# A change to a kernel

A Trainium2 kernel in raw Bass. Each change is traced through the code before it is run; then its result is given, and at the end why.

## The inputs

From the reference program:

~~~python
D_MODEL = 1024
BATCH = 1
SEQ = 256
DEPTH = 2
HEAD_DIM = 64
ROT_DIM = HEAD_DIM // 4
ROPE_THETA = 500000.0
NORM_EPS = 1e-6
Q_BLOCK = 128
D_FF = 2816
NEG_INF = -1e30
A_GROUPS = 4
A_CHUNK = 128
A_WIDTH = A_GROUPS * HEAD_DIM
B_HEADS = 12
B_KV_HEADS = 3
B_WIDTH = B_HEADS * HEAD_DIM
B_KV_WIDTH = B_KV_HEADS * HEAD_DIM
CMP_LEN = 32
CMP_STRIDE = 16
CMP_HIDDEN = 256
SLC_BLOCK = 64
SLC_TOPN = 8
WINDOW = 512
N_BRANCH = 3
FORCE_SCORE = 1e4
C_HEADS = 8
C_WIDTH = C_HEADS * HEAD_DIM
IDX_HEADS = 4
IDX_DIM = 32
IDX_ROT = IDX_DIM // 4
DSA_TOPK = 256
D_HEADS = 8
D_WIDTH = D_HEADS * HEAD_DIM
MOBA_BLOCK = 256
MOBA_TOPK = 3
EVEN_SPLITS = (2 * A_WIDTH, B_WIDTH) + (B_KV_WIDTH,) * 6 + (B_HEADS * N_BRANCH,)
ODD_SPLITS = (C_WIDTH, HEAD_DIM, HEAD_DIM, IDX_HEADS * IDX_DIM, IDX_DIM, IDX_HEADS, D_WIDTH, D_WIDTH, D_WIDTH)
EVEN_IN = sum(EVEN_SPLITS)
ODD_IN = sum(ODD_SPLITS)
MIX_OUT = A_WIDTH + B_WIDTH
N_EVEN = (DEPTH + 1) // 2
N_ODD = DEPTH // 2
DEPTH_2 = 1
def setup_inputs(seed=0):
    out = dict(first_inputs(seed))
    for name, value in second_inputs(seed + 1).items():
        if name != "x":
            out[name + "_2"] = value
    return out
def setup_inputs(seed=0):
    import zlib
    import numpy as np
    out = dict(_drawn_inputs(seed))
    spreads = {}
    factors = {'ev_cmp_pos_k': 4.312,
     'g_mix_2': 3.409,
     'w1_2': 3.445,
     'w2_2': 3.109,
     'a0_2': 3.999,
     'k_k_2': 62.1,
     'k_a_2': 2.902,
     'lnx_g_2': 58.16,
     'lnx_b_2': 40.218,
     'b_rgate_2': 34.49,
     'b_igate_2': 18.587,
     'g_ffn_2': 2.749,
     'b_rg_2': 6.04,
     'b_re_2': 27.786,
     'g_final_2': 28.014,
     'conv_b_2': 7.695,
     'b_ada_f_2': 3.105}
    for name, (base, spread) in spreads.items():
        noise = np.random.default_rng([zlib.crc32(name.encode()), seed]).standard_normal(out[name].shape)
        drawn = base * np.exp(spread * noise) if base else spread * noise
        out[name] = jnp.asarray(drawn.astype(out[name].dtype))
    for name, factor in factors.items():
        out[name] = (out[name] * factor).astype(out[name].dtype)
    return out
~~~

## The kernel

This version passes the check below. Parts that the changes do not touch are left out, as marked.

~~~python
from contextlib import ExitStack
import numpy as np
import concourse.bass as bass
from concourse import mybir
ALU = mybir.AluOpType
ACT = mybir.ActivationFunctionType
F32 = mybir.dt.float32
F32R = mybir.dt.float32r
I32 = mybir.dt.int32
U32 = mybir.dt.uint32
AX = mybir.AxisListType
P = 128
T = 256
D = 1024
NEG = -1e30
# ... lines 16 to 20 left out
NAR = 29984
# ... lines 22 to 102 left out
    def wait_ge(self, sem, value):
        if self.seen.get(id(sem), 0) < value:
            self.seen[id(sem)] = value
            self.eng.wait_ge(sem, value)
    def up(self, sem):
        self.count[id(sem)] = self.count.get(id(sem), 0) + 1
        self.last = (sem, self.count[id(sem)])
        return sem, 1
    def own(self):
        if self.last is not None:
            self.wait_ge(*self.last)
# ... lines 114 to 121 left out
    place, before, user, cyc = [], [], {}, 0
# ... lines 123 to 132 left out
def build(nc, W, S, K, XI, POS, OUT):
    with ExitStack() as ctx:
# ... lines 135 to 139 left out
        WE = W[rows.index(("moea", 0)):len(rows)].rearrange("(e x) p n -> e x p n", x=3)
# ... lines 141 to 143 left out
        with ExitStack() as c2:
            c2.enter_context(nc.sbuf_tensor("CGAP", [P, COFF["sgu_wT"][0]], F32))
# ... lines 146 to 148 left out
            c2.enter_context(nc.sbuf_tensor("KGAP", [P, NCOL + KOFF["madd0"][0] - COFF["sgu_wT"][0] - 4096 - 1024 - 512], F32))
# ... lines 150 to 152 left out
        SQ = sb("SQ", [P, 8, T])
# ... lines 154 to 157 left out
        acc = sb("acc", [P, 2, 256])
        with ExitStack() as c2:
            AR = c2.enter_context(nc.sbuf_tensor("AR", [P, NAR], F32))
        with ExitStack() as c2:
# ... lines 162 to 166 left out
            c2.enter_context(nc.sbuf_tensor("WGAP", [P, NAR - 8192 - SRING * 4096], F32))
            WH = c2.enter_context(nc.sbuf_tensor("WH", [P, SRING, SLOT], F32R))
            WL = c2.enter_context(nc.sbuf_tensor("WL", [P, SRING, SLOT], F32R))
        with ExitStack() as c2:
            c2.enter_context(nc.sbuf_tensor("OGAP", [P, 5120], F32))
            OH = c2.enter_context(nc.sbuf_tensor("OH", [P, 8, T], F32R))
            OL = c2.enter_context(nc.sbuf_tensor("OL", [P, 8, T], F32R))
        with ExitStack() as c2:
            EH1 = c2.enter_context(nc.sbuf_tensor("EH1", [P, SLOT], F32R))
            EL1 = c2.enter_context(nc.sbuf_tensor("EL1", [P, SLOT], F32R))
            c2.enter_context(nc.sbuf_tensor("EGAP", [P, NAR - SRING * 4096 - 4096], F32))
            XS = c2.enter_context(nc.sbuf_tensor("XS", [P, 4, 2, 1024], F32R))
            EH0, EH2, EL2, EH3, EL3, EL0 = [c2.enter_context(nc.sbuf_tensor(n, [P, SLOT], F32R)) for n in ("EH0", "EH2", "EL2", "EH3", "EL3", "EL0")]
        with ExitStack() as c2:
            c2.enter_context(nc.sbuf_tensor("MGAP", [P, NAR - 640], F32))
            MK = c2.enter_context(nc.sbuf_tensor("MK", [P, 640], F32R))
        EH, EL = (EH0, EH1, EH2, EH3), (EL0, EL1, EL2, EL3)
        ps = ctx.enter_context(nc.psum_tensor("ps", [P, 8, 512], F32))
        d_pos, d_x, d_cons, d_cols, d_mats, d_out = signals("d_pos d_x d_cons d_cols d_mats d_out")
        d_ring = signals("d_ring0 d_ring1 d_ring2 d_ring3")
        (v_own,) = signals("v_own")
        a_wh, v_wl, p_raw = signals("a_wh v_wl p_raw")
        a_sq, p_ss, a_rms, v_xn, a_hh, v_hl, v_eps = signals("a_sq p_ss a_rms v_xn a_hh v_hl v_eps")
        v_sq, v_rs, v_gu = signals("v_sq v_rs v_gu")
        p_gu, a_silu, v_mul, a_ah, v_al, p_dn, p_res, v_x = signals("p_gu a_silu v_mul a_ah v_al p_dn p_res v_x")
        v_ada, p_ada, v_mod, a_tab, v_tab = signals("v_ada p_ada v_mod a_tab v_tab")
        p_pt, v_z, a_z, p_hT, a_hT, v_hT = signals("p_pt v_z a_z p_hT a_hT v_hT")
        a_mk, p_s, v_nm, a_e, p_t, a_pt, v_pt, p_o, v_o, v_fin = signals("a_mk p_s v_nm a_e p_t a_pt v_pt p_o v_o v_fin")
        p_ot, a_oh, v_ol, p_pr = signals("p_ot a_oh v_ol p_pr")
        g_kv, g_ms, p_kt, a_kt, v_kt, a_uv = signals("g_kv g_ms p_kt a_kt v_kt a_uv")
        a_hid, p_hid, p_kc, p_vb = signals("a_hid p_hid p_kc p_vb")
        p_sg, v_sg, a_gate, p_cs, v_cm, a_ce, v_cp = signals("p_sg v_sg a_gate p_cs v_cm a_ce v_cp")
        p_ct, a_ct, p_co, v_co = signals("p_ct a_ct p_co v_co")
        v_rope2, p_ix, v_ix = signals("v_rope2 p_ix v_ix")
# ... lines 201 to 207 left out
        (v_ev,) = signals("v_ev")
# ... lines 209 to 212 left out
        def C(n, a=None, b=None):
            o, w = COFF[n]
            a, b = (0, w) if a is None else (a, b)
            return cols[:, o + a:o + b]
        def KC(n, a=None, b=None):
            o, w = KOFF[n]
            a, b = (0, w) if a is None else (a, b)
            return cons[:, o + a:o + b]
        ident = KC("ident")
# ... lines 222 to 229 left out
        RB = NAR - SRING * 4096
        def carve(*segs):
            segs = [list(x) for x in segs]
            def get(n):
                for sg_ in segs:
                    if sg_[1] - sg_[0] >= n:
                        sg_[0] += n
                        return AR[:, sg_[0] - n:sg_[0]]
                raise AssertionError((n, segs))
            return get
# ... lines 240 to 394 left out
        RC = small[:, 492:494]
# ... lines 396 to 404 left out
        def act_late_norm(act, q, tag, x, gain, before=(), between=(), columns=False):
# ... lines 406 to 431 left out
        def dve_late_norm(v, q, tag, before=(), between=(), columns=False):
# ... lines 433 to 581 left out
        def dve_tables(v, q):
# ... lines 583 to 610 left out
            v.tensor_scalar(kk_, kk_, -1.0, float(np.pi / 2), ALU.mult, ALU.add).then_inc(*q.up(v_tab))
# ... lines 612 to 637 left out
            v.tensor_scalar(sp[:, 6], sp[:, 5], -8.0, None, ALU.mult).then_inc(*q.up(v_tab))
# ... lines 639 to 656 stand in the diff
                        q.wait_ge(v_hl, 4 * SPLIT_NORM["nm_0" if tag == "evin" else "nm_1"] + k // 2 + 1)
                        c = slice((k % 4) * 512, (k % 4) * 512 + w)
# ... lines 659 to 685 stand in the diff
            return [Z[:, th, c0 + 128 * p:c0 + 128 * p + 128] for th in range(2) for p in range(n)]
        def twice(Z, c0, n, w=64):
            return [Z[:, th, c0 + w * h:c0 + w * h + w] for h in range(n) for th in range(2)]
        def pe_heads(pe, q, blocks, g0, banks, rows=128):
            for i in range(0, len(blocks), 4):
                g, b = g0 + i // 4, banks[(i // 4) % 2]
                if i >= 8:
                    copied(q, g - 2)
                for w, z in enumerate(blocks[i:i + 4]):
                    hd_ = z.shape[-1]
                    for r in range(0, rows, hd_):
                        o = ps[r:r + hd_, b, w * 128:(w + 1) * 128]
                        m = pe.matmul(o, z, ident, start=True, stop=True) if r else pe.transpose(o, z, ident)
                m.then_inc(*q.up(p_hT))
        def copy_heads(eng, q, dst, n, g0, banks, parity, rows=128):
            for i in range(0, n, 4):
                g, b = g0 + i // 4, banks[(i // 4) % 2]
                if g % 2 != parity:
                    continue
                q.wait_ge(p_hT, g + 1)
                o = dst[:, i:min(i + 4, n), :]
                s = ps[0:rows, b, 0:128 * min(4, n - i)].rearrange("d (h t) -> d h t", t=128)
                if parity:
                    eng.tensor_copy(o, s).then_inc(*q.up(v_hT))
                else:
                    eng.activation(o, s, ACT.Copy).then_inc(*q.up(a_hT))
        def dve_rope(v, q, Z, c0, nh, hd, half, tmp, done):
            zv = Z[:, :, c0:c0 + nh * hd].rearrange("p a (h d) -> p a h d", d=hd)
            x1, x2 = zv[:, :, :, 0:half], zv[:, :, :, half:2 * half]
            step = 8 // half
            sh = [P, 2, nh, half]
            co = cosT.rearrange("p (a f s) -> p a f s", a=2, s=step)[:, :, :, 0].unsqueeze(2).broadcast_to(sh)
            sn = sinT.rearrange("p (a f s) -> p a f s", a=2, s=step)[:, :, :, 0].unsqueeze(2).broadcast_to(sh)
            n = 2 * nh * half
            t1 = tmp[:, 0:n].rearrange("p (a h f) -> p a h f", a=2, h=nh)
            t2 = tmp[:, n:2 * n].rearrange("p (a h f) -> p a h f", a=2, h=nh)
            q.wait_ge(a_tab, 3)
            q.own()
            v.tensor_tensor(t1, x1, sn, ALU.mult).then_inc(*q.up(v_own))
            v.tensor_tensor(t2, x2, sn, ALU.mult).then_inc(*q.up(v_own))
            q.own()
            v.tensor_tensor(x1, x1, co, ALU.mult).then_inc(*q.up(v_own))
            v.tensor_tensor(x2, x2, co, ALU.mult).then_inc(*q.up(v_own))
            q.own()
            v.tensor_tensor(x1, x1, t2, ALU.subtract).then_inc(*q.up(v_own))
            v.tensor_tensor(x2, x2, t1, ALU.add).then_inc(*q.up(done))
        SB = SQ[:, :, :].rearrange("p (a b) t -> p a (b t)", a=2)
        stats = small[:, 200:344].rearrange("p (i n) -> p i n", n=12)
        mkI, mkC, mkS = MK[:, 0:128], MK[:, 128:256], MK[:, 256:640]
        def act_masks(act, q):
            act.activation(mkI, ident, ACT.Copy).then_inc(*q.up(a_mk))
            act.activation(mkC, KC("madd0"), ACT.Copy).then_inc(*q.up(a_mk))
# ... lines 738 to 745 left out
        def pe_scores(pe, q, items, i, i0, first):
            br, th, heads, qT, kT, V, mask = items[i]
            nk = 128 * (th + 1)
# ... lines 749 to 760 left out
        def dve_scores(v, q, items, i, i0):
            nk = 128 * (items[i][1] + 1)
# ... lines 763 to 768 left out
        def act_exp(act, q, items, i, i0, ch0):
            nk = 128 * (items[i][1] + 1)
# ... lines 771 to 777 left out
        def pe_turn(pe, q, items, i, i0, s0):
            th = items[i][1]
            nk = 128 * (th + 1)
            sbv = SB[:, i % 2, 0:4 * nk].rearrange("p (h k) -> p h k", h=4)
            blk = item_blocks(th)
# ... lines 783 to 807 left out
        def pe_outs(pe, q, items, i, i0, s0, PT):
            br, th, heads, qT, kT, V, mask = items[i]
            blk = item_blocks(th)
# ... lines 811 to 827 left out
        def pe_attention(pe, q, items, i0, s0, PT, first, side=iter(())):
# ... lines 829 to 837 left out
        def act_attention(act, q, items, i0, ch0, PT, side=iter(())):
# ... lines 839 to 845 left out
        def dve_attention(v, q, items, i0, ch0, PT, finish, side=iter(())):
            n = len(items)
            for i in range(-1, n + 1):
                if i + 1 < n:
                    dve_scores(v, q, items, i + 1, i0)
                if 0 <= i < n:
                    dve_turn(v, q, items, i, i0, ch0, PT)
                next(side, None)
                if i >= 1:
                    dve_outs(v, q, items, i - 1, i0, finish)
                next(side, None)
# ... lines 857 to 866 left out
        def act_proj_out(act, q, s):
            for n in range(4):
                oh, ol, x = o_parts(n)
                q.wait_ge(p_ot, 4 * s + n + 1)
                act.activation(oh, x, ACT.Copy).then_inc(*q.up(a_oh))
# ... lines 872 to 889 left out
        def dve_proj_add(v, q, tag, g):
# ... lines 891 to 897 left out
            else:
                xv = XT[:, 2 * g:2 * g + 2, :].rearrange("p a t -> p (a t)")
# ... lines 900 to 921 stand in the diff
        ctmp = eTmp[:, 0:512].rearrange("p (h d) -> p h d", h=8)
        otmp = get(256).rearrange("p (h d) -> p h d", h=4)
        vS = uv[:, :, 256:512]
# ... lines 925 to 929 left out
        def causal_of(mixer):
            def causal(q, th):
                q.wait_ge(a_mk, 2 * mixer + 2)
                return mkC, 128 * th
            return causal
# ... lines 935 to 941 stand in the diff
                q.wait_ge(a_hid, 2)
                for c in range(2):
                    m = pe.transpose(ps[:, (7, 5)[w], 45 * c:45 * c + 45], hidt[0:45, w, c * 128:(c + 1) * 128], ident[0:45, 0:45])
                m.then_inc(*q.up(p_hid))
            yield
            q.wait_ge(v_ev, 6)
# ... lines 948 to 951 left out
            yield
            q.wait_ge(v_ev, 8)
            for g in range(3):
# ... lines 955 to 960 stand in the diff
                    m = pe.matmul(ps[:, (7, 5)[a], g * 64:(g + 1) * 64], sw[:, g, :], vS[:, a, g * 64:(g + 1) * 64], start=True, stop=True)
                m.then_inc(*q.up(p_sg))
                yield
# ... lines 964 to 986 left out
        def act_even_side(act, q):
            for _ in range(5):
                yield
            for a in range(2):
                pv = pc[:, a, :, 0:15]
# ... lines 992 to 1000 left out
        def dve_even_side(v, q):
# ... lines 1002 to 1027 left out
            def before(a):
                pv = pc[:, a, :, 0:15]
# ... lines 1030 to 1036 left out
            def behind(a):
                pv = pc[:, a, :, 0:15]
                q.wait_ge(a_ce, a + 1)
                v.tensor_reduce(cst[:, 1, a, :], pv, AX.X, ALU.add).then_inc(*q.up(v_own))
# ... lines 1041 to 1043 left out
                q.wait_ge(a_gate, 1)
                v.tensor_tensor(cst[:, 1, a, :], cst[:, 1, a, :], gv[:, a, :, 0], ALU.mult).then_inc(*q.up(v_own))
                q.own()
                v.tensor_tensor(pv, pv, KC("cm01", 15 * a, 15 * a + 15).unsqueeze(1).broadcast_to([P, 12, 15]), ALU.mult).then_inc(*q.up(v_cp))
# ... lines 1048 to 1055 left out
            for a in range(2):
                for n, (h0, h1) in enumerate(((0, 8), (8, 12))):
                    q.wait_ge(p_co, 2 * a + n + 1)
                    q.own()
                    v.tensor_tensor(ctmp[:, 0:h1 - h0, :], ps[:, 7, 0:64 * (h1 - h0)].rearrange("p (h d) -> p h d", d=64),
                                    cst[:, 1, a, h0:h1].unsqueeze(2).broadcast_to([P, h1 - h0, 64]), ALU.mult).then_inc(*q.up(v_co))
                    q.own()
                    v.tensor_tensor(Ob[:, a, h0:h1], Ob[:, a, h0:h1], ctmp[:, 0:h1 - h0, :], ALU.add).then_inc(*q.up(v_own))
                    q.own()
# ... lines 1065 to 1086 stand in the diff
                for lp in range(16):
                    i = order.index((tag, lp // 8))
                    q.wait_ge(*ring_at(i))
                    m = pe.matmul(ps[0:45, 4 + w, 0:256], blk[:, w, lp].rearrange("p h n -> p (h n)"),
# ... lines 1091 to 1146 stand in the diff
                                       op0=ALU.mult, op1=ALU.add, accum_out=ssq[:, a:a + 1]).then_inc(*q.up(v_own))
            q.own()
            v.tensor_scalar(ssq, ssq, 1.0 / 256, 1e-6, ALU.mult, ALU.add).then_inc(*q.up(v_ev))
            q.wait_ge(a_uv, 2)
# ... lines 1151 to 1154 left out
            v.tensor_tensor(sw, sw, KC("triT").unsqueeze(1).broadcast_to([P, 4, 128]), ALU.mult).then_inc(*q.up(v_ev))
            def finish(v, q, item, o, r):
                br, th, heads = item[0], item[1], item[2]
                v.tensor_tensor(r, r, gv[:, th, heads[0]:heads[0] + 4, 1 + br], ALU.mult).then_inc(*q.up(v_own))
                q.own()
                z = Ob[:, th, heads[0]:heads[0] + 4, :]
                if br == 0:
                    v.tensor_tensor(z, o, r.unsqueeze(2).broadcast_to([P, 4, 64]), ALU.mult).then_inc(*q.up(v_o))
                else:
                    v.tensor_tensor(otmp, o, r.unsqueeze(2).broadcast_to([P, 4, 64]), ALU.mult).then_inc(*q.up(v_o))
# ... lines 1165 to 1167 left out
            def every_other():
                while True:
                    next(steps, None)
                    yield
                    yield
# ... lines 1173 to 1202 stand in the diff
        Oh = oO.rearrange("p a (h d) -> p a h d", d=64)
        def index_view(x, th):
            return x[:, 0:128] if th == 0 else x[:, 128:384]
# ... lines 1206 to 1211 stand in the diff
        odd_items = []
        for br in (1, 0):
            for th in range(2):
                for g in range(2):
# ... lines 1216 to 1270 stand in the diff
                rh = rl[:, 0:4 * nk].rearrange("p (b h n) -> p h b n", b=2, h=2)
# ... lines 1272 to 1278 stand in the diff
                    q.own()
# ... lines 1280 to 1306 stand in the diff
        XB = XG[:, 0:4 * (T + 3)].rearrange("p (c t) -> p c t", c=4)
        GB = XG[:, 4 * (T + 3):8 * T + 12].rearrange("p (c t) -> p c t", c=4)
        SG = get(16 * T).rearrange("p (c t) -> p c t", c=16)
        get = carve((0, 4096), (4096 + 36 * T + 12, NAR))
# ... lines 1311 to 1375 left out
        def act_win2(act, q):
            n0 = at[("win2", 0)]
            for g in range(18):
                pv = ps[:, g % 4, :].rearrange("p (c t) -> p c t", c=2)
# ... lines 1380 to 1390 left out
        def dve_win2(v, q):
            n0 = at[("win2", 0)]
            for g in range(18):
                pv = ps[:, g % 4, :].rearrange("p (c t) -> p c t", c=2)
# ... lines 1395 to 1826 left out
        get = carve((8192, RB))
# ... lines 1828 to 1841 left out
        PB = get(128).rearrange("p (a n) -> p a n", a=4)
# ... lines 1843 to 1867 left out
        base, end = PB[:, 2, :], PB[:, 3, :]
# ... lines 1869 to 2206 left out
        def sync_experts(sp_, q):
            row0 = rows.index(("moea", 0))
            n0 = order.index(("moea", 0))
            for u in range(PASSES):
# ... lines 2211 to 2213 left out
                for x in range(2):
                    n = n0 + 2 * u + x
                    q.wait_ge(*slot_read(n - RING))
                    src = W[row0 + 3 * u + x] if u < N_EXP else WE[bass.ds(e, 1), x]
                    sp_.dma_start(ring[:, n % RING, :], src).then_inc(d_ring[n % RING], 16)
                for d in ([] if u < 2 else [u - 2] if u < PASSES - 1 else [u - 2, u - 1, u]):
# ... lines 2220 to 2225 left out
                    src = W[row0 + 3 * d + 2] if d < N_EXP else WE[bass.ds(e, 1), 2]
                    sp_.dma_start(MD[:, d % 2, :], src).then_inc(d_md[d % 2], 16)
        def xr(tag):
            return lambda i: (v_x, XRES[tag] + i + 1)
# ... lines 2230 to 2234 left out
        def tensor_program(pe):
# ... lines 2236 to 2242 stand in the diff
            pe_units(pe, q, "f2_0", lambda b: [xr("evout")(b - 4)], lambda b: [(v_ol, b + 1)])
# ... lines 2244 to 2250 stand in the diff
            pe_units(pe, q, "f2_1", lambda b: [xr("odout")(b - 4)], lambda b: [(v_ol, 4 + b + 1)])
# ... lines 2252 to 2259 left out
        def scalar_program(act):
# ... lines 2261 to 2264 left out
            act_late_norm(act, q, "f1_0", lambda i: (d_x, 16), C("n1_0"), before=(0, 1), between=(2,))
# ... lines 2266 to 2272 stand in the diff
            act_proj_out(act, q, 0)
            act_split(act, q, 44, 45, 46, 47, 48, 49)
            act_late_norm(act, q, "f2_0", xr("evout"), C("n2_0"))
            act_units(act, q, "f2_0")
# ... lines 2277 to 2283 stand in the diff
            act_proj_out(act, q, 1)
            act_split(act, q, 124, 125, 126, 127, 128, 129)
            act_late_norm(act, q, "f2_1", xr("odout"), C("n2_1"))
            act_units(act, q, "f2_1")
            act_two_norms(act, q, xr("f2_1"))
# ... lines 2289 to 2300 left out
        def vector_program(v):
            q = Line(v)
            v.memset(epsc, 1e-6).then_inc(*q.up(v_eps))
            for i in range(4):
                dve_late_low(v, q, "f1_0", C("n1_0"), i)
            dve_late_norm(v, q, "f1_0", before=(0, 1), between=(2,))
            dve_split(v, q, 3, 4)
            dve_units(v, q, "f1_0", dve_tables)
# ... lines 2309 to 2315 stand in the diff
            dve_split(v, q, 44, 45, 46, 47)
# ... lines 2317 to 2323 left out
            dve_residual(v, q, "f2_0", ("f1_1", C("n1_1")))
            dve_late_norm(v, q, "f1_1", between=tail("f2_0"))
# ... lines 2326 to 2333 stand in the diff
            for g in range(4):
# ... lines 2335 to 2373 left out
        def sync_program(sp_):
# ... lines 2375 to 2383 left out
            for n in range(4):
                q.wait_ge(v_xn, 4 * NORMED["final"] + n + 1)
                sp_.dma_start(OUT[:, 2 * n:2 * n + 2, :], SQ[:, 2 * n:2 * n + 2, :]).then_inc(d_out, 16)
# ... lines 2387 to 2393 left out
def pack_weights(i):
# ... lines 2395 to 2410 left out
        units(f"f2_{l}", i["ffn2_w_gate"][l], i["ffn2_w_up"][l], i["ffn2_w_down"][l])
# ... lines 2412 to 2425 stand in the diff
            for a in range(2):
# ... lines 2427 to 2443 left out
    W = np.empty((len(rows), P, SLOT), np.float32)
# ... lines 2445 to 2508 left out
~~~

## The check

Each version is built for the chip and then run in the instruction-level simulator with its race detector on. The run must end, and the outputs must be finite and agree with the reference within bounds. A version can fail by a data race, a semaphore race, a deadlock, NaN or inf, wrong values, a read of memory that it has not written, or a refusal by the build. The simulator fills memory that was never written with NaN and refuses most reads of bytes that still belong to an earlier tile. The race detector takes semaphore waits and drains, with what follows from them, as order. Queue order serves between TensorE's matmuls and transposes, except in the row-tile case below; on another engine it does not order a compute instruction's write after an earlier compute instruction's read, whatever the distance. It also counts as data races, when nothing orders them, two engines on one PSUM bank and 32-partition quadrant, reads included; two matmuls from different row tiles of one tiling mode into one bank and quadrant; and two Pool instructions in which different Q7 cores both read or both write the same 16 partitions, the cores being counted from each operand's start partition. A wait on an engine's compute instruction covers its earlier compute instructions. Most reads of SBUF or PSUM bytes last written under another tensor's name are refused, padding included.

## Change 1, to the kernel above

~~~diff
--- before.py
+++ after.py
@@ -639,18 +639,18 @@
         def act_softplus(act, q):
             q.wait_ge(v_tab, 2)
             act.activation(sp[:, 2], sp[:, 1], ACT.Exp, scale=-1.0).then_inc(*q.up(a_tab))
-        def pe_proj_tok(pe, q, tag, ncol, bank):
+        def pe_proj_tok(pe, q, tag, ncol, bank, side):
             t0 = 10 * (tag == "odin")
             for g in range(5):
                 w = min(512, ncol - 512 * g)
                 for th in range(2):
                     t = 2 * g + th
-                    b = t % 8
-                    if t < 8:
+                    b = t % 4
+                    if t < 4:
                         for x in bank(b):
                             q.wait_ge(*x)
                     else:
-                        q.wait_ge((v_z, a_z)[th], t0 // 2 + 1)
+                        q.wait_ge((v_z, a_z)[th], t0 // 2 + t // 2 - 1)
                     for k in range(8):
                         n = at[(tag, g, k // 4)]
                         q.wait_ge(v_wl, n + 1)
@@ -659,27 +659,30 @@
                         ts_ = slice(th * 128, th * 128 + 128)
                         m = mm3(pe, ps[:, b, 0:w], HH[:, k, ts_], HL[:, k, ts_], hi(n)[:, c], lo(n)[:, c], k == 0, k == 7)
                     m.then_inc(*q.up(p_pt))
+                    next(side, None)
                 if g == 0:
                     pe_late_norm(pe, q, "nm_0" if tag == "evin" else "nm_1", columns=True)
-        def act_proj_tok(act, q, tag, ncol, Z):
+        def act_proj_tok(act, q, tag, ncol, Z, side):
             n0 = at[(tag, 0, 0)]
             for g in range(5):
                 w = min(512, ncol - 512 * g)
                 act_split(act, q, *{0: (n0 + 5, n0 + 6), 1: (n0 + 7, n0 + 8), 2: (n0 + 9,)}.get(g, ()))
                 q.wait_ge(p_pt, 10 * (tag == "odin") + 2 * g + 2)
                 q.wait_ge(v_rs, LATE["nm_0" if tag == "evin" else "nm_1"] + 1)
-                act.activation(Z[:, 1, 512 * g:512 * g + w], ps[:, (2 * g + 1) % 8, 0:w], ACT.Copy, scale=RC[:, 1:2]).then_inc(*q.up(a_z))
-        def dve_proj_tok(v, q, tag, ncol, Z):
+                act.activation(Z[:, 1, 512 * g:512 * g + w], ps[:, (2 * g + 1) % 4, 0:w], ACT.Copy, scale=RC[:, 1:2]).then_inc(*q.up(a_z))
+                next(side, None)
+        def dve_proj_tok(v, q, tag, ncol, Z, side):
             n0 = at[(tag, 0, 0)]
             for g in range(5):
                 w = min(512, ncol - 512 * g)
                 q.wait_ge(p_pt, 10 * (tag == "odin") + 2 * g + 1)
                 q.own()
-                v.tensor_scalar(Z[:, 0, 512 * g:512 * g + w], ps[:, (2 * g) % 8, 0:w], RC[:, 0:1], None, ALU.mult).then_inc(*q.up(v_z))
+                v.tensor_scalar(Z[:, 0, 512 * g:512 * g + w], ps[:, (2 * g) % 4, 0:w], RC[:, 0:1], None, ALU.mult).then_inc(*q.up(v_z))
                 dve_split(v, q, *{0: (n0 + 5, n0 + 6), 1: (n0 + 7, n0 + 8), 2: (n0 + 9,)}.get(g, ()))
-        def z_done(q, stage):
-            q.wait_ge(v_z, 5 * stage + 5)
-            q.wait_ge(a_z, 5 * stage + 5)
+                next(side, None)
+        def z_done(q, stage, n=5):
+            q.wait_ge(v_z, 5 * stage + n)
+            q.wait_ge(a_z, 5 * stage + n)
         def copied(q, g):
             q.wait_ge(*((v_hT, (g + 1) // 2) if g % 2 else (a_hT, g // 2 + 1)))
         def pairs(Z, c0, n):
@@ -900,22 +903,24 @@
                 v.tensor_tensor(xv, ps[:, 4 + g, :], xv, ALU.add).then_inc(*q.up(v_x))
         get = carve((4096, RB))
         eZ = get(2 * 2468).rearrange("p (a n) -> p a n", a=2)
-        get = carve((0, 2048), (RB, NAR - 640), (2048, 4096))
+        kct = [AR[:, o:o + T] for o in [RB + 18432 + i * T for i in range(5)] + [RB + 9728]]
+        get = carve((RB, RB + 4096))
+        blk = get(2 * 16 * 45).rearrange("p (w l h n) -> p w l h n", w=2, l=16, h=3)
+        QN = AR[:, RB + 8192:RB + 9728].rearrange("p (n t) -> p n t", n=12)
+        get = carve((RB + 9984, RB + 14336), (RB + 18432, NAR - 640))
+        eQT = get(1536).rearrange("p (n t) -> p n t", n=12)
+        eKT = get(1536).rearrange("p (n t) -> p n t", n=12)
+        eTmp = AR[:, RB + 18432:RB + 19008]
+        kv2 = SQ[:, 0:6, :].rearrange("p k t -> p (k t)").rearrange("p (a w h c d) -> p a w h c d", a=2, w=2, h=3, c=2)
+        get = carve((0, 4096), (RB + 4096, RB + 8192), (RB + 14336, RB + 18432))
         eO = get(2 * 1024).rearrange("p (a n) -> p a n", a=2)
-        QN = get(1536).rearrange("p (n t) -> p n t", n=12)
-        kv2 = get(2 * 2 * 192 * 2).rearrange("p (a w h c d) -> p a w h c d", a=2, w=2, h=3, c=2)
-        kct = get(2 * 3 * T).rearrange("p (w h t) -> p w h t", w=2, h=3)
-        blk = get(2 * 16 * 45).rearrange("p (w l h n) -> p w l h n", w=2, l=16, h=3)
         uv = get(2 * 512).rearrange("p (a n) -> p a n", a=2)
-        eTmp = get(2 * 576)
         hd = get(2 * 3 * 128).rearrange("p (c g r n) -> p c g r n", c=2, g=3, r=4)
         VB = get(3 * 256).rearrange("p (g r d) -> p g r d", g=3, r=4)
         pc = get(2 * 12 * 32).rearrange("p (a h n) -> p a h n", a=2, h=12)
         hid = get(2 * 2 * 45).rearrange("p (w c n) -> p w c n", w=2, c=2)
         hidt = get(2 * 256).rearrange("p (w n) -> p w n", w=2)
         KCB = get(96)[:, 0:90].rearrange("p (g b n) -> p g b n", g=3, b=2)
-        eQT = get(1536).rearrange("p (n t) -> p n t", n=12)
-        eKT = get(1536).rearrange("p (n t) -> p n t", n=12)
         gts = get(72).rearrange("p (a n) -> p a n", a=2)
         pct = get(2 * 3 * 128).rearrange("p (a g t) -> p a g t", a=2, g=3)
         ePT = get(2048).rearrange("p (a n) -> p a n", a=2)
@@ -935,7 +940,7 @@
         even_items = [(br, th, [4 * g + r for r in range(4)],
                        lambda h, th=th: eQT[64 * (h % 2):64 * (h % 2) + 64, 6 * th + h // 2, :],
                        lambda h, n, br=br: eKT[64 * (h % 2):64 * (h % 2) + 64, 6 * br + 2 * (h // 4):6 * br + 2 * (h // 4) + n, :],
-                       lambda h, kb, br=br: eZ[:, kb, 2048 + 192 * br + 64 * (h // 4):2048 + 192 * br + 64 * (h // 4) + 64], causal_of(0))
+                       lambda h, kb, br=br: eZ[:, kb, 1536 + 192 * br + 64 * (h // 4):1536 + 192 * br + 64 * (h // 4) + 64], causal_of(0))
                       for th in range(2) for br in range(2) for g in range(3)]
         def pe_even_side(pe, q):
             for w in range(2):
@@ -955,6 +960,7 @@
                 for c in range(2):
                     m = pe.matmul(ps[:, 5, g * 64:(g + 1) * 64], hd[:, c, g].rearrange("p r n -> p (r n)"), C("w2v", 64 * c, 64 * c + 64), start=c == 0, stop=c == 1)
             m.then_inc(*q.up(p_vb))
+            q.wait_ge(v_ev, 4)
             for a in range(2):
                 q.wait_ge(v_ev, (7, 9)[a])
                 for g in range(4):
@@ -1065,22 +1071,81 @@
                     yield
                 if a == 0:
                     yield
-        def pe_even(pe, q):
-            z_done(q, 0)
-            pe_heads(pe, q, pairs(eZ, 512, 6), 0, [0, 1])
+        def pe_even_early(pe, q):
+            for _ in range(5):
+                yield
+            z_done(q, 0, 2)
+            pe_heads(pe, q, pairs(eZ, 0, 6), 0, [4, 5])
+            yield
             q.wait_ge(g_kv, 4)
             for i in range(6):
+                if i in (2, 3):
+                    copied(q, i - 1)
+                if i >= 4:
+                    q.wait_ge(a_kt, i - 3)
+                    q.wait_ge(v_kt, i - 3)
                 for a in range(2):
-                    m = pe.transpose(ps[:, 2 + i, a * 128:(a + 1) * 128], kv2[:, a, i // 3, i % 3].rearrange("p c d -> p (c d)"), ident)
+                    m = pe.transpose(ps[:, KT_BANKS[i], a * 128:(a + 1) * 128], kv2[:, a, i // 3, i % 3].rearrange("p c d -> p (c d)"), ident)
                 m.then_inc(*q.up(p_kt))
+            yield
             q.wait_ge(v_ev, 1)
-            copied(q, 1)
-            copied(q, 2)
-            pe_heads(pe, q, pairs(eZ, 512, 6), 3, [0, 1])
-            q.wait_ge(a_kt, 2)
-            q.wait_ge(v_kt, 2)
+            q.wait_ge(a_kt, 4)
+            q.wait_ge(v_kt, 4)
+            pe_heads(pe, q, pairs(eZ, 0, 6), 3, [5, 4])
+            yield
             q.wait_ge(g_kv, 8)
-            pe_heads(pe, q, [kv2[:, th, h // 3, h % 3].rearrange("p c d -> p (c d)") for h in range(6) for th in range(2)], 6, [2, 3])
+            q.wait_ge(a_kt, 6)
+            q.wait_ge(v_kt, 6)
+            pe_heads(pe, q, [kv2[:, th, h // 3, h % 3].rearrange("p c d -> p (c d)") for h in range(6) for th in range(2)], 6, [6, 7])
+            yield
+        def act_even_early(act, q):
+            yield
+            yield
+            copy_heads(act, q, QN, 12, 0, [4, 5], 0)
+            act_masks(act, q)
+            for w in range(2):
+                for h in range(3):
+                    i = 3 * w + h
+                    q.wait_ge(p_kt, i + 1)
+                    q.wait_ge(v_ev, 1)
+                    q.wait_ge(v_kt, i + 1)
+                    act.activation(kct[i][0:64, :], ps[0:64, KT_BANKS[i], 0:T], ACT.Copy).then_inc(*q.up(a_kt))
+            yield
+            copy_heads(act, q, eQT, 12, 3, [5, 4], 0)
+            copy_heads(act, q, eKT, 12, 6, [6, 7], 0)
+            yield
+        def dve_even_early(v, q):
+            yield
+            yield
+            copy_heads(v, q, QN, 12, 0, [4, 5], 1)
+            q.wait_ge(p_hT, 3)
+            z_done(q, 0, 3)
+            dve_rope(v, q, eZ, 0, 18, 64, 8, eTmp, v_ev)
+            yield
+            for w in range(2):
+                for h in range(3):
+                    i = 3 * w + h
+                    q.wait_ge(p_kt, i + 1)
+                    v.tensor_copy(kct[i][64:128, 0:T - 1], ps[64:128, KT_BANKS[i], 1:T]).then_inc(*q.up(v_kt))
+            q.own()
+            q.wait_ge(p_pt, 8)
+            for w, pn in enumerate(("pos_k", "pos_v")):
+                for h in range(3):
+                    base = kct[3 * w + h]
+                    lo8 = base.rearrange("p (n l c) -> p l n c", n=16, c=2)[:, 0:8, 0:15, 0]
+                    hi8 = base.rearrange("p (n l c) -> p l n c", n=16, c=2)[:, 0:8, 1:16, 0]
+                    pv = C(pn).unsqueeze(2)
+                    q.wait_ge(a_kt, 3 * w + h + 1)
+                    v.tensor_tensor(blk[:, w, 0:8, h, :], lo8, pv[:, 0:8].broadcast_to([P, 8, 15]), ALU.add)
+                    ins = v.tensor_tensor(blk[:, w, 8:16, h, :], hi8, pv[:, 8:16].broadcast_to([P, 8, 15]), ALU.add)
+            ins.then_inc(*q.up(v_ev))
+            copy_heads(v, q, eQT, 12, 3, [5, 4], 1)
+            copy_heads(v, q, eKT, 12, 6, [6, 7], 1)
+            yield
+        KT_BANKS = (6, 7, 5, 4, 6, 7)
+        def pe_even(pe, q):
+            for g in range(3, 6):
+                copied(q, g)
             q.wait_ge(d_mats, 16)
             q.wait_ge(v_ev, 2)
             for w, tag in enumerate(("cmpk", "cmpv")):
@@ -1091,56 +1156,26 @@
                                   ring[:, i % RING, :].rearrange("p (l n) -> p l n", l=8)[:, lp % 8, :], start=lp == 0, stop=lp == 15)
                     if lp % 8 == 7:
                         m.then_inc(*q.up(p_raw))
-            q.wait_ge(v_ev, 4)
             def first(q):
-                for g in range(3, 9):
+                z_done(q, 0)
+                for g in range(6, 9):
                     copied(q, g)
             pe_attention(pe, q, even_items, 0, 0, ePT, first, pe_even_side(pe, q))
         def act_even(act, q):
-            copy_heads(act, q, QN, 12, 0, [0, 1], 0)
-            act_masks(act, q)
-            for w in range(2):
-                for h in range(3):
-                    i = 3 * w + h
-                    q.wait_ge(p_kt, i + 1)
-                    q.wait_ge(v_kt, i + 1)
-                    act.activation(kct[0:64, w, h, :], ps[0:64, 2 + i, 0:T], ACT.Copy).then_inc(*q.up(a_kt))
-            copy_heads(act, q, eQT, 12, 3, [0, 1], 0)
             z_done(q, 0)
-            act.activation(uv, eZ[:, :, 0:512], ACT.Gelu_apprx_tanh).then_inc(*q.up(a_uv))
-            copy_heads(act, q, eKT, 12, 6, [2, 3], 0)
+            act.activation(uv, eZ[:, :, 1956:2468], ACT.Gelu_apprx_tanh).then_inc(*q.up(a_uv))
             q.wait_ge(v_ev, 3)
             act.activation(ssq, ssq, ACT.Sqrt).then_inc(*q.up(a_uv))
-            act.activation(gts, eZ[:, :, 2432:2468], ACT.Sigmoid).then_inc(*q.up(a_gate))
+            act.activation(gts, eZ[:, :, 1920:1956], ACT.Sigmoid).then_inc(*q.up(a_gate))
             for w in range(2):
                 q.wait_ge(p_raw, 2 * w + 2)
                 act.activation(hidt[0:45, w, :], ps[0:45, 4 + w, 0:256], ACT.Gelu_apprx_tanh).then_inc(*q.up(a_hid))
             act_attention(act, q, even_items, 0, 0, ePT, act_even_side(act, q))
         def dve_even(v, q):
             z_done(q, 0)
-            copy_heads(v, q, QN, 12, 0, [0, 1], 1)
-            q.wait_ge(p_hT, 3)
-            dve_rope(v, q, eZ, 512, 18, 64, 8, eTmp, v_ev)
-            for w in range(2):
-                for h in range(3):
-                    i = 3 * w + h
-                    q.wait_ge(p_kt, i + 1)
-                    v.tensor_copy(kct[64:128, w, h, 0:T - 1], ps[64:128, 2 + i, 1:T]).then_inc(*q.up(v_kt))
-            q.own()
-            for w, pn in enumerate(("pos_k", "pos_v")):
-                for h in range(3):
-                    base = kct[:, w, h, :]
-                    lo8 = base.rearrange("p (n l c) -> p l n c", n=16, c=2)[:, 0:8, 0:15, 0]
-                    hi8 = base.rearrange("p (n l c) -> p l n c", n=16, c=2)[:, 0:8, 1:16, 0]
-                    pv = C(pn).unsqueeze(2)
-                    q.wait_ge(a_kt, 3 * w + h + 1)
-                    v.tensor_tensor(blk[:, w, 0:8, h, :], lo8, pv[:, 0:8].broadcast_to([P, 8, 15]), ALU.add)
-                    ins = v.tensor_tensor(blk[:, w, 8:16, h, :], hi8, pv[:, 8:16].broadcast_to([P, 8, 15]), ALU.add)
-            ins.then_inc(*q.up(v_ev))
-            copy_heads(v, q, eQT, 12, 3, [0, 1], 1)
-            copy_heads(v, q, eKT, 12, 6, [2, 3], 1)
             v.memset(hd, 0.0).then_inc(*q.up(v_own))
             q.wait_ge(a_uv, 1)
+            q.wait_ge(p_hT, 9)
             for a in range(2):
                 q.own()
                 v.tensor_tensor_reduce(out=SQ[:, a, :], in0=vS[:, a, :], in1=vS[:, a, :], scale=1.0, scalar=0.0,
@@ -1173,30 +1208,32 @@
             q.wait_ge(a_gate, 1)
             dve_attention(v, q, even_items, 0, 0, ePT, finish, every_other())
         def pool_even(pool, q):
-            z_done(q, 0)
+            z_done(q, 0, 3)
             for a in range(2):
                 for w in range(2):
-                    src = eZ[:, a, 1664 + 192 * w:1664 + 192 * (w + 1)].rearrange("p (h d) -> p h d", h=3)
+                    src = eZ[:, a, 1152 + 192 * w:1152 + 192 * (w + 1)].rearrange("p (h d) -> p h d", h=3)
                     pool.tensor_copy(kv2[:, a, w], src.unsqueeze(2).broadcast_to([P, 3, 2, 64])).then_inc(*q.up(g_kv))
             q.wait_ge(p_kt, 6)
             q.wait_ge(v_ev, 1)
             for a in range(2):
                 for w in range(2):
-                    src = eZ[:, a, 1280 + 192 * w:1280 + 192 * (w + 1)].rearrange("p (h d) -> p h d", h=3)
+                    src = eZ[:, a, 768 + 192 * w:768 + 192 * (w + 1)].rearrange("p (h d) -> p h d", h=3)
                     pool.tensor_copy(kv2[:, a, w], src.unsqueeze(2).broadcast_to([P, 3, 2, 64])).then_inc(*q.up(g_kv))
+            z_done(q, 0)
             pool.memset(VB, 0.0).then_inc(*q.up(g_ms))
             pool.memset(pc, 0.0).then_inc(*q.up(g_ms))
             pool.memset(KCB, 0.0).then_inc(*q.up(g_ms))
         get = carve((4096, RB))
         oZ = get(2 * 2340).rearrange("p (a n) -> p a n", a=2)
-        get = carve((0, 2048), (RB, NAR - 640), (2048, 4096))
-        oO = get(2 * 1024).rearrange("p (a n) -> p a n", a=2)
-        oTmp = get(2 * 800)
-        IT = get(6 * 128)[0:64, :].rearrange("p (n t) -> p n t", n=6)
+        get = carve((RB, RB + 4096), (RB + 8192, RB + 14336))
         oQD, oKD, oQC = [get(8 * 128).rearrange("p (n t) -> p n t", n=8) for _ in range(3)]
         oKC = get(2 * 128).rearrange("p (n t) -> p n t", n=2)
-        wk = get(384)
-        rl = get(1024)
+        get = carve((0, 4096), (RB + 4096, RB + 8192), (RB + 14336, RB + 18432))
+        oO = get(2 * 1024).rearrange("p (a n) -> p a n", a=2)
+        oTmp = AR[:, 4096 + 4680:RB]
+        IT = SQ[0:64, 0:3, :].rearrange("p k t -> p (k t)").rearrange("p (n t) -> p n t", n=6)
+        wk = acc.rearrange("p a n -> p (a n)")[:, 0:384]
+        rl = SQ[:, 3:7, :].rearrange("p k t -> p (k t)")
         oPT = get(2048).rearrange("p (a n) -> p a n", a=2)
         wi = small[:, 104:112].rearrange("p (a h) -> p a h", a=2)
         m8 = small[:, 112:120]
@@ -1206,6 +1243,8 @@
         def chosen(q, th):
             q.wait_ge(a_mk, 4)
             q.wait_ge(v_ix, 3 + th)
+            for g in range(15, 18):
+                copied(q, g)
             return index_view(mkS, th), 0
         def half64(h):
             return slice(64 * (h % 2), 64 * (h % 2) + 64)
@@ -1216,55 +1255,82 @@
                     heads = [4 * g + r for r in range(4)]
                     if br == 0:
                         odd_items.append((0, th, heads, lambda h, th=th: oQC[half64(h), 4 * th + h // 2, :],
-                                          lambda h, n: oKC[half64(h), 0:n, :], lambda h, kb: oZ[:, kb, 1600:1664], chosen))
+                                          lambda h, n: oKC[half64(h), 0:n, :], lambda h, kb: oZ[:, kb, 1764:1828], chosen))
                     else:
                         odd_items.append((1, th, heads, lambda h, th=th: oQD[half64(h), 4 * th + h // 2, :],
                                           lambda h, n: oKD[half64(h)].rearrange("p (a n) t -> p n a t", a=2)[:, h // 2, 0:n, :],
-                                          lambda h, kb: oZ[:, kb, 1664 + 64 * h:1728 + 64 * h], causal_of(1)))
+                                          lambda h, kb: oZ[:, kb, 1828 + 64 * h:1892 + 64 * h], causal_of(1)))
         ITEMS0, CHUNKS0, SECONDS0 = 12, 18, 6
-        def pe_odd(pe, q):
-            z_done(q, 1)
+        def pe_odd_early(pe, q):
+            yield
+            yield
             q.wait_ge(v_rope2, 1)
-            pe_heads(pe, q, [oZ[:, th, 2176 + 64 * p:2240 + 64 * p] for th in range(2) for p in range(2)] + twice(oZ, 2304, 1, 32), 9, [0, 1], 64)
-            q.wait_ge(v_rope2, 2)
-            pe_heads(pe, q, pairs(oZ, 576, 4), 11, [2, 3])
-            pe_heads(pe, q, pairs(oZ, 1088, 4), 13, [4, 5])
+            pe_heads(pe, q, [oZ[:, th, 64 * p:64 * p + 64] for th in range(2) for p in range(2)] + twice(oZ, 128, 1, 32), 9, [4, 5], 64)
+            yield
+            yield
             copied(q, 9)
             copied(q, 10)
-            pe_heads(pe, q, pairs(oZ, 0, 4), 15, [0, 1])
-            copied(q, 11)
-            pe_heads(pe, q, twice(oZ, 512, 1), 17, [2, 2])
             for th in range(2):
                 nk = 128 * (th + 1)
-                if th:
-                    q.wait_ge(v_ix, th)
                 for h in range(4):
                     r = slice(32 * (h % 2), 32 * (h % 2) + 32)
-                    m = pe.matmul(ps[:, 6 + h % 2, (h // 2) * nk:(h // 2) * nk + nk], IT[r, 2 * th + h // 2, :], IT[r, 4:5 + th, :], start=True, stop=True)
+                    m = pe.matmul(ps[:, 4 + 2 * th + h % 2, (h // 2) * nk:(h // 2) * nk + nk], IT[r, 2 * th + h // 2, :], IT[r, 4:5 + th, :], start=True, stop=True)
                 m.then_inc(*q.up(p_ix))
+            yield
+            yield
+            yield
+            q.wait_ge(v_rope2, 2)
+            q.wait_ge(v_ix, 2)
+            pe_heads(pe, q, pairs(oZ, 164, 4), 11, [4, 5])
+            pe_heads(pe, q, pairs(oZ, 676, 4), 13, [6, 7])
+            yield
+        def pe_odd(pe, q):
+            q.wait_ge(v_rope2, 3)
+            copied(q, 11)
+            copied(q, 12)
+            pe_heads(pe, q, pairs(oZ, 1252, 4), 15, [4, 5])
+            copied(q, 13)
+            pe_heads(pe, q, twice(oZ, 1188, 1), 17, [6, 6])
             def first(q):
-                for g in range(12, 18):
+                z_done(q, 1)
+                for g in range(11, 18):
                     copied(q, g)
-                q.wait_ge(v_ix, 2)
             pe_attention(pe, q, odd_items, ITEMS0, SECONDS0, oPT, first)
+        def act_odd_early(act, q):
+            yield
+            copy_heads(act, q, IT, 6, 9, [4, 5], 0, 64)
+            yield
+            act_masks(act, q)
+            yield
+            copy_heads(act, q, oQD, 8, 11, [4, 5], 0)
+            copy_heads(act, q, oKD, 8, 13, [6, 7], 0)
+            yield
         def act_odd(act, q):
-            copy_heads(act, q, IT, 6, 9, [0, 1], 0, 64)
-            copy_heads(act, q, oQD, 8, 11, [2, 3], 0)
-            copy_heads(act, q, oKD, 8, 13, [4, 5], 0)
-            copy_heads(act, q, oQC, 8, 15, [0, 1], 0)
-            act_masks(act, q)
+            copy_heads(act, q, oQC, 8, 15, [4, 5], 0)
             act_attention(act, q, odd_items, ITEMS0, CHUNKS0, oPT)
-        def dve_odd(v, q):
-            z_done(q, 1)
-            dve_rope(v, q, oZ, 2176, 5, 32, 4, oTmp, v_rope2)
-            dve_rope(v, q, oZ, 0, 25, 64, 8, oTmp, v_rope2)
-            copy_heads(v, q, IT, 6, 9, [0, 1], 1, 64)
-            copy_heads(v, q, oQD, 8, 11, [2, 3], 1)
-            copy_heads(v, q, oKD, 8, 13, [4, 5], 1)
-            copy_heads(v, q, oQC, 8, 15, [0, 1], 1)
-            copy_heads(v, q, oKC, 2, 17, [2, 2], 1)
-            q.own()
-            v.tensor_scalar(wi, oZ[:, :, 2336:2340], 0.5, None, ALU.mult).then_inc(*q.up(v_own))
+        def topk(v, q):
+            for th in range(2):
+                w_, ms = index_view(wk, th), index_view(mkS, th)
+                for r in range(8):
+                    q.own()
+                    v.max(m8, w_).then_inc(*q.up(v_own))
+                    q.own()
+                    v.match_replace(w_, m8, w_, -3e38).then_inc(*q.up(v_own))
+                    if r % 2:
+                        yield
+                q.own()
+                v.tensor_scalar(w_, w_, -2e38, NEG, ALU.is_gt, ALU.mult).then_inc(*q.up(v_own))
+                q.own()
+                v.tensor_tensor(ms, w_, KC("madd%d" % th), ALU.add).then_inc(*q.up(v_ix))
+                yield
+        def dve_odd_early(v, q, chosen_first):
+            z_done(q, 1, 1)
+            dve_rope(v, q, oZ, 0, 5, 32, 4, oTmp, v_rope2)
+            yield
+            copy_heads(v, q, IT, 6, 9, [4, 5], 1, 64)
+            yield
+            q.own()
+            v.tensor_scalar(wi, oZ[:, :, 160:164], 0.5, None, ALU.mult).then_inc(*q.up(v_own))
             for th in range(2):
                 nk = 128 * (th + 1)
                 rv = rl[:, 0:4 * nk].rearrange("p (b n) -> p b n", b=2)
@@ -1272,7 +1338,7 @@
                 w_ = index_view(wk, th)
                 q.own()
                 q.wait_ge(p_ix, th + 1)
-                v.tensor_scalar(rv, ps[:, 6:8, 0:2 * nk], float(32 ** -0.5), 0.0, ALU.mult, ALU.max).then_inc(*q.up(v_ix))
+                v.tensor_scalar(rv, ps[:, 4 + 2 * th:6 + 2 * th, 0:2 * nk], float(32 ** -0.5), 0.0, ALU.mult, ALU.max).then_inc(*q.up(v_ix))
                 q.own()
                 v.tensor_scalar(w_, rh[:, 0, 0, :], wi[:, th, 0:1], None, ALU.mult).then_inc(*q.up(v_own))
                 for h in range(1, 4):
@@ -1280,27 +1346,24 @@
                     v.scalar_tensor_tensor(out=w_, in0=rh[:, h // 2, h % 2, :], scalar=wi[:, th, h:h + 1], in1=w_, op0=ALU.mult, op1=ALU.add).then_inc(*q.up(v_own))
                 q.own()
                 v.tensor_tensor(w_, w_, KC("madd%d" % th), ALU.add).then_inc(*q.up(v_own))
-            def topk():
-                for th in range(2):
-                    w_, ms = index_view(wk, th), index_view(mkS, th)
-                    for r in range(8):
-                        q.own()
-                        v.max(m8, w_).then_inc(*q.up(v_own))
-                        q.own()
-                        v.match_replace(w_, m8, w_, -3e38).then_inc(*q.up(v_own))
-                        if r % 2:
-                            yield
-                    q.own()
-                    v.tensor_scalar(w_, w_, -2e38, NEG, ALU.is_gt, ALU.mult).then_inc(*q.up(v_own))
-                    q.own()
-                    v.tensor_tensor(ms, w_, KC("madd%d" % th), ALU.add).then_inc(*q.up(v_ix))
-                    if th == 1:
-                        yield
+            z_done(q, 1, 3)
+            dve_rope(v, q, oZ, 164, 16, 64, 8, oTmp, v_rope2)
+            yield
+            for _ in range(5):
+                next(chosen_first)
+            copy_heads(v, q, oQD, 8, 11, [4, 5], 1)
+            copy_heads(v, q, oKD, 8, 13, [6, 7], 1)
+            z_done(q, 1, 4)
+            dve_rope(v, q, oZ, 1188, 9, 64, 8, oTmp, v_rope2)
+            yield
+        def dve_odd(v, q, chosen_rest):
+            copy_heads(v, q, oQC, 8, 15, [4, 5], 1)
+            copy_heads(v, q, oKC, 2, 17, [6, 6], 1)
             def finish(v, q, item, o, r):
                 br, th, heads = item[0], item[1], item[2]
                 h0 = heads[0] + 8 * br
                 v.tensor_tensor(Oh[:, th, h0:h0 + 4, :], o, r.unsqueeze(2).broadcast_to([P, 4, 64]), ALU.mult).then_inc(*q.up(v_o))
-            dve_attention(v, q, odd_items, ITEMS0, CHUNKS0, oPT, finish, topk())
+            dve_attention(v, q, odd_items, ITEMS0, CHUNKS0, oPT, finish, chosen_rest)
         get = carve((4096, RB + 4096))
         RKV = get(12 * T).rearrange("p (c t) -> p c t", c=12)
         XG = get(8 * T + 12)
@@ -2236,7 +2299,7 @@
             q = Line(pe)
             pe_units(pe, q, "f1_0", none, none)
             q.wait_ge(v_mod, 2)
-            pe_proj_tok(pe, q, "evin", 2468, lambda b: [xr("f1_0")(b) if b < 4 else (v_mul, 22) if b < 7 else (a_rms, 2)])
+            pe_proj_tok(pe, q, "evin", 2468, lambda b: [xr("f1_0")(b)], pe_even_early(pe, q))
             pe_even(pe, q)
             pe_proj_out(pe, q, 0, eO, (v_fin, 6))
             pe_proj_res(pe, q, "evout", 4, (v_ol, 4), lambda b: [{4: (a_pt, 12), 5: (v_pt, 6)}.get(b, (v_o, 12))])
@@ -2244,7 +2307,7 @@
             q.wait_ge(v_mod, 12)
             pe_units(pe, q, "f1_1", lambda b: [(v_mul, 44)], lambda b: [xr("f2_0")(b)])
             q.wait_ge(v_mod, 22)
-            pe_proj_tok(pe, q, "odin", 2340, lambda b: [xr("f1_1")(b) if b < 4 else (v_mul, 66) if b < 7 else (a_rms, 5)])
+            pe_proj_tok(pe, q, "odin", 2340, lambda b: [xr("f1_1")(b)], pe_odd_early(pe, q))
             pe_odd(pe, q)
             pe_proj_out(pe, q, 1, oO, (v_o, 20))
             pe_proj_res(pe, q, "odout", 4, (v_ol, 8), lambda b: [{4: (a_pt, 20), 5: (v_pt, 10)}.get(b, (v_o, 20))])
@@ -2266,7 +2329,7 @@
             act_split(act, q, 3, 4)
             act_units(act, q, "f1_0", act_tables)
             act_late_norm(act, q, "nm_0", xr("f1_0"), C("nm_0"), between=tail("f1_0"), columns=True)
-            act_proj_tok(act, q, "evin", 2468, eZ)
+            act_proj_tok(act, q, "evin", 2468, eZ, act_even_early(act, q))
             act_even(act, q)
             q.wait_ge(v_fin, 6)
             act_split(act, q, 43)
@@ -2277,7 +2340,7 @@
             act_late_norm(act, q, "f1_1", xr("f2_0"), C("n1_1"), between=tail("f2_0"))
             act_units(act, q, "f1_1", act_softplus)
             act_late_norm(act, q, "nm_1", xr("f1_1"), C("nm_1"), between=tail("f1_1"), columns=True)
-            act_proj_tok(act, q, "odin", 2340, oZ)
+            act_proj_tok(act, q, "odin", 2340, oZ, act_odd_early(act, q))
             act_odd(act, q)
             q.wait_ge(v_o, 20)
             act_split(act, q, 123)
@@ -2309,7 +2372,7 @@
             dve_residual(v, q, "f1_0", ("nm_0", C("nm_0")))
             dve_late_norm(v, q, "nm_0", between=tail("f1_0"), columns=True)
             q.wait_ge(d_mats, 16)
-            dve_proj_tok(v, q, "evin", 2468, eZ)
+            dve_proj_tok(v, q, "evin", 2468, eZ, dve_even_early(v, q))
             dve_even(v, q)
             dve_split(v, q, 43)
             dve_proj_out(v, q, 0)
@@ -2326,8 +2389,9 @@
             dve_units(v, q, "f1_1", dve_softplus)
             dve_residual(v, q, "f1_1", ("nm_1", C("nm_1")))
             dve_late_norm(v, q, "nm_1", between=tail("f1_1"), columns=True)
-            dve_proj_tok(v, q, "odin", 2340, oZ)
-            dve_odd(v, q)
+            chosen_steps = topk(v, q)
+            dve_proj_tok(v, q, "odin", 2340, oZ, dve_odd_early(v, q, chosen_steps))
+            dve_odd(v, q, chosen_steps)
             dve_split(v, q, 123)
             dve_proj_out(v, q, 1)
             dve_split(v, q, 124, 125, 126, 127)
@@ -2412,14 +2476,14 @@
     w = i["ev_w_in"][0]
     b = [0, 512, 1280, 1472, 1664, 1856, 2048, 2240, 2432, 2468]
     a_, q, kc, vc, ksl, vsl, kw, vw, gl = [w[:, b[n]:b[n + 1]] for n in range(9)]
-    ev = np.concatenate([a_, q, ksl, kw, kc, vc, vsl, vw, gl], 1)
+    ev = np.concatenate([q, ksl, kw, kc, vc, vsl, vw, gl, a_], 1)
     w = i["od_w_in"][0]
     sz = [512, 64, 64, 128, 32, 4, 512, 512, 512]
     b = [0]
     for s in sz:
         b.append(b[-1] + s)
     qc, kc, vc, qi, ki, wi, qd, kd, vd = [w[:, b[n]:b[n + 1]] for n in range(9)]
-    od = np.concatenate([qc, kc, qd, kd, vc, vd, qi, ki, wi], 1)
+    od = np.concatenate([qi, ki, wi, qd, kd, kc, qc, vc, vd], 1)
     for tag, m in (("evin", ev), ("odin", od)):
         m = np.concatenate([m, np.zeros((1024, 2560 - m.shape[1]), m.dtype)], 1)
         for gi in range(5):
~~~

### Trace

1. Hunks in order.
 - `pe_proj_tok`, `act_proj_tok`, `dve_proj_tok`: banks `t % 4`, a `side` generator stepped after each t (PE) or g (ACT, DVE); `z_done` takes n.
 - Even buffers: `kct`, `QN`, `eTmp` at fixed AR offsets, `kv2` in SQ, the rest re-carved.
 - V columns move to 1536+; the `v_ev` 4 wait moves into the side.
 - `pe/act/dve_even_early`, `KT_BANKS`; shorter even bodies; Pool waits `z_done(q, 0, 3)`.
 - Odd buffers: `IT`, `rl` in SQ, `wk` in acc, `oTmp` in AR; `*_odd_early`; `topk` lifted out.
 - Callers and packed column order.

2. Bank reuse in `pe_proj_tok`. t=4 waits v_z ≥ 5·stage+1 (g=0 read from bank 0); t=5 waits a_z at the same count; t=9 waits a_z ≥ 5·stage+3, the g=2 reader of bank 1. Each is the latest reader of that bank. Closed. Banks 4..7 lose their `v_mul`/`a_rms` waits; the first early users wait z_done(0,2) or `v_rope2` 1, and those DVE and ACT instructions come later on the queues than `v_mul` and `a_rms`. A wait covers earlier instructions, so that closes.

3. Columns. Even: q 0–768, ksl 768, kw 960, kc 1152, vc 1344, vsl 1536, vw 1728, gl 1920–1956, a_ 1956–2468. Rope of 18 heads ends at 1152; Pool reads 1152–1536, then 768–1152; V is 1536+192·br; gates and gelu match. Odd: qi 0, ki 128, wi 160, qd 164, kd 676, kc 1188, qc 1252, vc 1764, vd 1828–2340. Ropes cover 0–160, 164–1188 and 1188–1764. z_done n=1 gives 512 columns, 3 gives 1536, 4 gives 2048: each enough.

4. Can the even side deadlock? PE calls 1..5 only yield; the call after t=5 waits v_z, a_z ≥ 2, both possible from p_pt 4. After t=6 it needs g_kv 4: Pool needs v_z, a_z 3, which need p_pt 5 and 6, given. K transposes i=2 and 3 wait copied(1) and copied(2), made in the g=2 calls of DVE and ACT. i=4 waits a_kt 1, v_kt 1: DVE makes v_kt in its g=3 call, needing p_pt 7, signalled by t=6 before the side step. ACT waits v_ev 1 from DVE's g=2 call. No cycle.

5. DVE then waits `p_pt` 8: t=7 follows on PE without needing more than a_z 2. The call after t=7 needs a_kt 4 and v_kt 4, then copied(3) before group 5, which DVE gives after blk. The blk loop needs a_kt 6, and ACT gives it from p_kt 6. After t=8, g_kv 8 and copied(6) = a_hT 4 come from Pool and ACT's g=3 call. Final waits close likewise.

6. Even banks: groups 0,1,2 in 4,5,4; K in 6,7,5,4,6,7; groups 3,4,5 in 5,4,5; groups 6,7,8 in 6,7,6. Reuse of 5 by i=2 waits copied(1); of 4 by i=3 copied(2); of 6 and 7 by i=4,5 waits a_kt and v_kt 1, 2; group 3 waits a_kt 4; group 6 waits a_kt 6. DVE and ACT share each K bank, but ACT waits `v_kt` i+1. `pe_even` waits copied 3..5 before p_raw in banks 4, 5, and `first` waits z_done and 6..8.

7. Space. `eZ` needs 4936 from 4096 and `kct` needs RB+19712 below MK; only SRING=5, RB=9504 fits. `RB+18432..19008` is eTmp, 576 = 2·288 for 18 heads. MK starts at RB+19840, above kct's end at RB+19712. oTmp is 9504−8776=728, and 16 heads need 512, 9 heads 288. In the last carve VB, pc, hidt, KCB, pct and otmp fit the second segment and ePT the third.

8. eTmp overlaps kct[0..2]. Does DVE's `tensor_copy(kct...)` write over t1, t2 still being read by rope? Queue order would not serve. Between them `dve_proj_tok` at g=3 runs `q.own()` with last = (v_ev, 1), so the rope's end is waited. ACT's half waits `v_ev` 1. Closed.

9. Do early buffers overwrite weights still to be read? WH slots are 2048 wide at RB, WL at RB+10240. QN, kct, eTmp and MK lie in slot 4 of WH or WL, used once g=2 is done; blk, eQT, eKT lie in slots 0, 1 (plus the tail of slot 4), used after p_pt 8 or after p_hT following t=7; slots 2, 3 and HH/HL (0..4096) are used after full z_done. This requires n0+5 in slot 4 and g=3 in slots 0, 1. The evin numbers seem to be 33..42, and a plain n % 5 would put 38 in slot 3. But the helper with `place, before, user, cyc` assigns slots and is left out, so plain modulo is not established. Every wait fits one consistent placement (38 in 4, 39 and 40 in 0 and 1, 41 and 42 in 2 and 3). Not decidable further.

10. SQ sharing. kv2 is 2·2·3·2·64=1536 = six rows. Pool writes after v_z 3, past the norm that read SQ. Second Pool pass waits `p_kt` 6. DVE's gelu sum into `SQ[:, a, :]` now waits `p_hT` 9, the last transpose of kv2. SB is written later by ACT, behind DVE's `v_nm`. Closed.

11. Odd side. PE after t=2 waits `v_rope2` 1: DVE's g=0 call needs a_z 6, from p_pt 12 and the norm, whose PE part is issued after t=1. After t=4, copied 9 and 10 come from the g=1 calls, needing p_pt 13 and 14. p_ix uses banks 4,5 then 6,7, so row tiles 0 and 32 never share a bank; th=1 is 2·256=512 columns. After t=7, `v_rope2` 2 and `v_ix` 2 come from DVE's g=2 call, needing p_ix and p_pt 16. DVE's g=3 call needs p_pt 17, then p_hT 12 and 14, then a_z 9 from p_pt 18. No cycle.

12. Odd reuse: banks 4..7 for groups 11..14 wait `v_ix` 2; groups 15, 16, 17 wait copied 11, 12, 13; `first` waits z_done and 11..17. `IT` (SQ rows 0–2) and `rl` (rows 3–6) are disjoint; wk is 384 of acc's 512. acc's other users are left out; the norm ends before.

13. topk yields five times per th; five `next` calls finish th=0 with v_ix 3. The rest gives v_ix 4 at the fifth step in `dve_attention`, i=1, well before item 6. mkS is written after p_pt 17, when g=2 is read.

14. The `v_ev` 4 wait in the side follows waits for 6 and 8 and adds nothing, yet scores read only eQT, eKT, mkI and mkC, covered by copied and `a_mk`, and V is read from eZ, covered by z_done.

15. Weighing: no printed line breaks. The riskiest new access is QN and eTmp over weight slot 4 while the projection still runs, ordered by `p_hT` after t=5; it rests on the unseen placement. Second is kct over eTmp, closed by the g=3 `q.own()`. A pass is forecast, with a data race or wrong values as the remaining risk.

Verdict before the run: it passes the check (chance of passing: 75 in 100).

### Result

The version passed the check. It also gave the right result on a Trainium2 chip.

## Why change 1 passed

A near version read memory that it had not written, or went out of bounds:

~~~text
RuntimeError: Attempt to read data for sbuf tensor MK (id: 44) accessed memory that's potentially conflicting with
  - AR (line 160, 
~~~

From that version to this one:

~~~diff
--- before.py
+++ after.py
@@ -904,9 +904,9 @@
         get = carve((4096, RB))
         eZ = get(2 * 2468).rearrange("p (a n) -> p a n", a=2)
-        kct = AR[:, RB + 18432:RB + 19968].rearrange("p (w h t) -> p w h t", w=2, h=3)
+        kct = [AR[:, o:o + T] for o in [RB + 18432 + i * T for i in range(5)] + [RB + 9728]]
         get = carve((RB, RB + 4096))
         blk = get(2 * 16 * 45).rearrange("p (w l h n) -> p w l h n", w=2, l=16, h=3)
         QN = AR[:, RB + 8192:RB + 9728].rearrange("p (n t) -> p n t", n=12)
-        get = carve((RB + 9728, RB + 14336), (RB + 18432, NAR - 640))
+        get = carve((RB + 9984, RB + 14336), (RB + 18432, NAR - 640))
         eQT = get(1536).rearrange("p (n t) -> p n t", n=12)
         eKT = get(1536).rearrange("p (n t) -> p n t", n=12)
@@ -1110,5 +1110,5 @@
                     q.wait_ge(v_ev, 1)
                     q.wait_ge(v_kt, i + 1)
-                    act.activation(kct[0:64, w, h, :], ps[0:64, KT_BANKS[i], 0:T], ACT.Copy).then_inc(*q.up(a_kt))
+                    act.activation(kct[i][0:64, :], ps[0:64, KT_BANKS[i], 0:T], ACT.Copy).then_inc(*q.up(a_kt))
             yield
             copy_heads(act, q, eQT, 12, 3, [5, 4], 0)
@@ -1127,10 +1127,10 @@
                     i = 3 * w + h
                     q.wait_ge(p_kt, i + 1)
-                    v.tensor_copy(kct[64:128, w, h, 0:T - 1], ps[64:128, KT_BANKS[i], 1:T]).then_inc(*q.up(v_kt))
+                    v.tensor_copy(kct[i][64:128, 0:T - 1], ps[64:128, KT_BANKS[i], 1:T]).then_inc(*q.up(v_kt))
             q.own()
             q.wait_ge(p_pt, 8)
             for w, pn in enumerate(("pos_k", "pos_v")):
                 for h in range(3):
-                    base = kct[:, w, h, :]
+                    base = kct[3 * w + h]
                     lo8 = base.rearrange("p (n l c) -> p l n c", n=16, c=2)[:, 0:8, 0:15, 0]
                     hi8 = base.rearrange("p (n l c) -> p l n c", n=16, c=2)[:, 0:8, 1:16, 0]
~~~

The tightest place is the sixth `kct` plane against `MK`. The `eZ` carve and the `kct` offsets fit only with `SRING` = 5, so `RB` = 29984 − 20480 = 9504, and `MK` starts at `NAR - 640` = 29344 = RB+19840.

In the near version, `kct = AR[:, RB + 18432:RB + 19968]` ends at 29472. Its last plane therefore covers the first 128 columns of `MK`, which are `mkI`. In `act_even_early`, `act_masks` writes `mkI` first and the `kct` copies follow, so those bytes are last written under the name `AR`. The simulator then refuses the read of `MK` and names `AR`, the rule being the check's own. The reading instruction is not named; it is likely a mask matmul in `pe_scores`, whose body is left out.

Here five planes end at RB+19712, 128 columns below `MK`. The sixth sits at RB+9728, directly after `QN` and before `eQT`, whose carve now begins at RB+9984.

The reuse of weight slot 4 during the projection, and of `eTmp` by `kct`, also had to hold. `p_hT`, signalled on the PE queue behind the t=5 matmuls, and the `q.own()` at g=3 order the printed part.

The trace in hindsight. Step 7 decided it: "MK starts at RB+19840, above kct's end at RB+19712" recounts to 29344 and 29216, exactly the margin whose loss broke the near version. The trace closed this in a line and ranked `QN` and `eTmp` over slot 4 as riskier; it never placed the sixth plane at RB+9728 to RB+9984 explicitly, though that range also clears `QN` and `eQT`.

Step 9 rested on slot placement in left-out lines; the pass shows no conflict there in the simulated run. Steps 10 and 12 leaned on left-out users of `SQ` and `acc`, and the pass supports them likewise.

To carry over. When scratch views of one large tensor are moved next to another named tensor in the same bytes, add up each view's end against that tensor's start, and check which name wrote the bytes last before each read.
